# A change to a kernel

A Trainium2 kernel in raw Bass. Each change is traced through the code before it is run; then its result is given, and at the end why.

## The inputs

From the reference program:

~~~python
D_MODEL = 1024
BATCH = 1
SEQ = 512
DEPTH = 1
D_MIX = D_MODEL
D_A = D_MIX // 2
D_B = D_MIX - D_A
N_HEADS_A = 8
HEAD_DIM_A = D_A // N_HEADS_A
N_GROUPS_B = 8
GROUP_DIM_B = D_B // N_GROUPS_B
CHUNK = 128
CONV_WIDTH = 31
D_IN = 2 * D_A + 2 * D_B
D_FF = -(-8 * D_MODEL // (3 * 256)) * 256
N_MOD = 6
EPS = 1e-6
DEPTH_2 = 2
HEAD_DIM = 64
FOX_HEADS = 8
NSA_HEADS = 8
NSA_KV_GROUPS = 2
NSA_GROUP_SIZE = NSA_HEADS // NSA_KV_GROUPS
CMP_BLOCK = 32
CMP_STRIDE = 16
SLC_BLOCK = 64
N_SELECT = 16
WINDOW = 512
Q_BLOCK = 128
POOL_WINDOWS = (2, 4, 8, 16)
POOL_GROUP = D_MODEL // len(POOL_WINDOWS)
FFN_HIDDEN = -(-8 * D_MODEL // (3 * 256)) * 256
RMS_EPS = 1e-6
NEG_INF = -1e30
BIG = 1e30
N_EVEN = (DEPTH_2 + 1) // 2
N_ODD = DEPTH_2 // 2
MIX_WIDTH = (FOX_HEADS + NSA_HEADS) * HEAD_DIM
KV_DIM = NSA_KV_GROUPS * HEAD_DIM
IN_COLS = sum(IN_SIZES)
_drawn_inputs = setup_inputs
def setup_inputs(seed=0):
    out = dict(first_inputs(seed))
    for name, value in second_inputs(seed + 1).items():
        if name != "x":
            out[name + "_2"] = value
    return out
def setup_inputs(seed=0):
    import zlib
    import numpy as np
    out = dict(_drawn_inputs(seed))
    spreads = {}
    factors = {'b_in': 4.644, 'a_ln_g': 4.483, 'a_ln_b': 8.0, 'b_conv_b': 4.27, 'b_gn_b': 6.684}
    for name, (base, spread) in spreads.items():
        noise = np.random.default_rng([zlib.crc32(name.encode()), seed]).standard_normal(out[name].shape)
        drawn = base * np.exp(spread * noise) if base else spread * noise
        out[name] = __import__('jax').numpy.asarray(drawn.astype(out[name].dtype))
    for name, factor in factors.items():
        out[name] = (out[name] * factor).astype(out[name].dtype)
    return out
~~~

## The kernel

This version passes the check below. Parts that the changes do not touch are left out, as marked.

~~~python
from contextlib import ExitStack
import numpy as np
import concourse.bass as bass
from concourse import mybir
F32 = mybir.dt.float32
F32R = mybir.dt.float32r
ALU = mybir.AluOpType
ACT = mybir.ActivationFunctionType
P = 128
S = 512
D = 1024
C = D // P
TC = S // P
DA = D // 2
CA = DA // P
# ... lines 16 to 20 left out
KH = CF // 2
NH = 8
# ... lines 23 to 28 stand in the diff
          ("gn_b", 4), ("conv_b", 4), ("conv_w", 4 * TAPS), ("on_a", 4), ("on_b", 4), ("norm_g2", 64),
          ("pool_s", 8)]
COL = {}
_at = 0
for _n, _w in _SIZES:
# ... lines 34 to 44 stand in the diff
    _b += 0 if _n == "pool" else 4 * G[_n]
    _o += 8 if _n == "pool" else (2 if _n.startswith("ffo") else 4) * G[_n]
def build_program(nc, xT, vec, ada_w, w_in, w_out, ffi, ffo, ln_rows, ws, bs, att_w, att_out, bf, pe, w1, w2,
                  pool_w, f2i, f2o, outT):
    ctx = ExitStack()
    with ctx:
        def sb(name, shape, dt=F32):
            return ctx.enter_context(nc.sbuf_tensor(name, shape, dt))
        def sem(name):
            return ctx.enter_context(nc.semaphore(name))
        RAW = [sb(f"raw{i}", [P, KH * P]) for i in range(4)]
        WH = [sb(f"w_hi{i}", [P, KH * P], F32R) for i in range(2)]
        WL = [sb(f"w_lo{i}", [P, KH * P], F32R) for i in range(2)]
        X = sb("x_res", [P, C, S])
# ... lines 59 to 61 left out
        TMP2 = sb("tmp2", [P, 2, S])
        VEC = sb("vec_sb", [P, NVEC])
        MOD = sb("mod", [P, 64])
        GS = sb("gs", [P, 3, C])
        PG = sb("pool_gs", [P, C])
        CACT = sb("c_act", [P, C])
        IDN = sb("ident", [P, P])
        ONE = sb("ones", [P, P])
        STAT = sb("stat", [P, 16])
        NHALF = sb("nhalf", [P, 4])
        ACC = TMP2[:, 0, :]
# ... lines 73 to 79 stand in the diff
            U = lb("u_act", [P, CA, S])
            V = lb("v_act", [P, CA, S])
            Y = lb("y_pad", [P, CA, S + TAPS - 1])
            SIG = lb("sig", [P, S])
            CV = lb("conv", [P, CA, S])
# ... lines 85 to 88 left out
            YA = lb("ya", [P, CA, S])
            GD = lb("gd", [P, P])
            GSEL = lb("gsel", [P, 2])
            SELG = lb("selg", [GB, CA, P])
            BN = lb("bn", [P, TC, 6])
# ... lines 94 to 99 stand in the diff
            with ExitStack() as sub:
# ... lines 101 to 111 left out
            FB = lb2("fox_bias", [P, 2, 10 * P])
# ... lines 113 to 117 left out
            VF = lb2("vf", [P, S])
            VST = lb2("v_slc_tok", [P, TC, P])
            VWT = lb2("v_win_tok", [P, TC, P])
            FQ = lb2("fq", [P, S])
            FK = lb2("fk", [P, S])
            NQ = lb2("nq", [P, S])
# ... lines 124 to 136 left out
        with ExitStack() as life:
# ... lines 138 to 141 left out
            M = lb3("m_out", [P, C, S])
# ... lines 143 to 148 left out
        ld = [sem(f"raw_loaded{i}") for i in range(4)]
# ... lines 150 to 155 stand in the diff
            "const_ready", "pool_chain", "c_ready", "mod_ready"))
        store_done = sem("store_done")
        wait_held = sem("wait_held")
        x_ready = sem("x_final")
        n_ms = sem("norm_mean_square")
        n_rs = sem("norm_power")
        n_dg = sem("norm_diagonal")
        n_rb = sem("norm_broadcast")
        n_sq = sem("norm_squares")
        n_used = sem("norm_squares_summed")
        n_acc = sem("norm_running_sum")
        n_t = sem("normed_chunk")
# ... lines 168 to 187 stand in the diff
        def split_lo(n, par, s, kc):
            nc.vector.wait_ge(whi, n + 1)
            nc.vector.tensor_tensor(WL[par][:, 0:kc * P], RAW[s][:, 0:kc * P],
                                    WH[par][:, 0:kc * P].bitcast(F32), ALU.subtract).then_inc(wlo, 1)
# ... lines 192 to 204 left out
        def phase_splits(name, eng, step, evac):
            kc, nxt = kc_of(name), follow(name)
# ... lines 207 to 222 left out
        def block(n, par, kc, hi, lo, k0, bank, start, stop, ready=None):
# ... lines 224 to 239 left out
        def pe_down(name, hid_ready):
            with nc.tensor.Fori(0, G[name]) as g:
                for t in range(4):
                    if t % 2 == 0:
                        nc.tensor.wait_ge(ev[t // 2], O0[name] // 2 + g)
# ... lines 245 to 267 stand in the diff
                                    IDN[:, :].rearrange("p (i t) -> p i t", i=1).to_broadcast([P, TC, P]),
                                    STAT[:, 4:8].rearrange("p (i t) -> p i t", t=1).to_broadcast([P, TC, P]),
                                    ALU.mult).then_inc(n_dg, 1)
# ... lines 271 to 282 stand in the diff
                if shift is None:
                    nc.scalar.activation(HH[:, k0 + k, :], TMP[:, k % 2, :], ACT.Copy).then_inc(n_hi, 1)
# ... lines 285 to 287 left out
        def dve_parts(nj_, K, src, gain, k0=0, shift=None):
# ... lines 289 to 321 left out
        def act_m(nj_, name, m, b, done, gain, sqscale=None):
            nc.scalar.wait_ge(mm, done)
            nc.scalar.activation(M[:, bass.ds(m, 1), :], PS[b][:, :].rearrange("p (a s) -> p a s", a=1), ACT.Copy,
                                 scale=gain)
# ... lines 326 to 347 left out
        xs = [sem(f"x_renewed{j}") for j in range(5)]
# ... lines 349 to 368 left out
        j1 = {k: sem("p1_" + k) for k in (
            "vt", "vtc", "bn", "bna", "msv", "rsv", "ln1", "ln", "conv", "gm", "xc", "sq", "var", "v32", "sd", "rc",
            "r8t", "r8", "gb", "gx", "yb", "sp", "ya1", "ya")}
# ... lines 372 to 387 left out
        def _(sp):
# ... lines 389 to 417 stand in the diff
                        sp.wait_ge(wlo, N0[name] + 4 * g + s - 3)
                        load(s, src[bass.ds(base + 4 * g + s, 1), :, :].rearrange("a p n -> (a p) n"), width)
            sp.wait_ge(wlo, 16)
            load(0, w_out[0], C * P)
            for s in range(1, 4):
                sp.wait_ge(raw_used, 61 + s)
                load(s, w_out[s], C * P)
            stream("w_out", w_out, C * P, first=1)
            stream("ffi0", ffi, C * P)
            stream("ffo0", ffo, KH * P)
            stream("att5", att_w, C * P)
# ... lines 429 to 432 left out
            for s in range(4):
# ... lines 434 to 440 stand in the diff
            for k in range(C):
                sp.wait_ge(xs[4], k + 1)
                sp.dma_start(outT[:, k, :], X[:, k, :]).then_inc(store_done, 16)
            sp.wait_ge(store_done, 16 * C)
        @blk.gpsimd
        def _(pool):
            cnt = [0]
            def chain(ins):
                cnt[0] += 1
                ins.then_inc(pool_chain, 1)
                pool.wait_ge(pool_chain, cnt[0])
# ... lines 452 to 461 left out
            chain(pool.memset(SELG[:, :, :], 0.0))
            sg = SELG[:, :, :].rearrange("g c (h d) -> g c h d", h=2)
# ... lines 464 to 480 stand in the diff
            chain(pool.memset(W2B[:, :, :], 0.0))
# ... lines 482 to 498 left out
            chain(pool.memset(GTS[:, :, :, :], 1.0))
# ... lines 500 to 505 stand in the diff
                    for i in range(TC):
                        pool.wait_ge(a6["fb"], 8 * it + 4 * half + i + 1)
                        pool.sem_inc(wait_held, 1)
                        dst = FB[:, half, foff(i) + i * P:foff(i) + (i + 1) * P]
                        pool.affine_select(out=dst, in_=dst, compare_op=ALU.is_ge, fill=NEG, base=0,
                                           pattern=[[-1, P]], channel_multiplier=1).then_inc(a6["fbm"], 1)
            for r, q in (("r1", "q1"), ("r2", "q2")):
                pool_rsqrt(nj[r])
                if q == "q2":
                    for w in range(4):
                        chain(pool.iota(PINV[:, w, :], pattern=[[1, S]], base=1, channel_multiplier=0,
                                        allow_small_or_imprecise_dtypes=True))
# ... lines 518 to 548 stand in the diff
                if i >= 2:
                    pe_.wait_ge(j1["vtc"], i - 1)
# ... lines 551 to 560 stand in the diff
            for c in range(CA):
                pe_.wait_ge(j1["sq"], c + 1)
                for i in range(TC):
# ... lines 564 to 569 stand in the diff
                if c >= 2:
# ... lines 571 to 582 left out
            for c in range(CA):
# ... lines 584 to 593 stand in the diff
                    if t == 0:
# ... lines 595 to 607 stand in the diff
                block(N0[name] + 4 * g + t, t % 2, C, HH, HL, 0, PS[t % 2], True, True, ready)
            lin("att5", 0, 0, nj["q0"].lo)
# ... lines 610 to 645 left out
            with pe_.Fori(0, 4) as it:
# ... lines 647 to 680 left out
                def pv(x):
# ... lines 682 to 684 left out
                    bank = PS[6] if kind == "fox" else PS[7]
                    dst = bank[q, i * P:(i + 1) * P]
                    if kind == "cmp":
                        m = pe_.matmul(dst, VCT[:, q], PT[0:NCMP, x % 3, 0:P], start=True, stop=False,
                                       skip_group_check=True)
# ... lines 690 to 716 left out
            with pe_.Fori(0, G["att_out"]) as g:
                for t in range(4):
                    if t == 0:
# ... lines 720 to 737 stand in the diff
                    pe_.wait_ge(ev[mo], O0["pool"] // 2 + gr)
                    for k in range(2):
                        m = pe_.matmul(PS[mo][:, :], RAW[gr][:, (2 * mo + k) * P:(2 * mo + k + 1) * P],
                                       PIN[:, 2 * gr + k, :], start=(k == 0), stop=(k == 1))
# ... lines 742 to 767 stand in the diff
                b, c = n % 2, n // 2
# ... lines 769 to 773 left out
                elif n < 12:
# ... lines 775 to 780 stand in the diff
            for c in range(CA):
# ... lines 782 to 784 left out
                act.activation(TMP[:, c % 2, :], CV[:, c, :], ACT.Square).then_inc(j1["sq"], 1)
            act.wait_ge(j1["v32"], 1)
# ... lines 787 to 799 stand in the diff
            act_parts(nj["n2"], C, shift=lambda k: MOD[:, 24 + k:25 + k])
# ... lines 801 to 807 stand in the diff
                bank, b = PS[t % 2], t % 2
                if (g, t) == (0, 0):
                    act.wait_ge(ld_att, 16 * 7)
                    act.activation(LX, bank[0:NH, :], ACT.Identity, bias=BF[:, 0:1]).then_inc(ev[b], 1)
                    act.wait_ge(a5["abs"], 1)
                    act.activation(LE, LA, ACT.Exp, scale=-1.0).then_inc(a5["ex"], 1)
# ... lines 814 to 878 left out
            def evac6(g, t):
                act.wait_ge(mm, N0["att6"] + 4 * g + t + 1)
                bank, b = PS[t % 2], t % 2
                dst = (FQ, FK, VF, NQ)[t]
# ... lines 883 to 886 left out
            def m_phase(name, r, norm_col):
# ... lines 888 to 891 left out
                else:
                    phase_splits(name, act, act_step, lambda g, t: act_m(
# ... lines 894 to 935 stand in the diff
                c, k = taps[done[0]]
# ... lines 937 to 939 left out
                else:
                    dve.wait_ge(j1["conv"], done[0])
                    ins = dve.scalar_tensor_tensor(CV[:, c, :], Y[:, c, k:k + S], w, CV[:, c, :], ALU.mult, ALU.add)
                ins.then_inc(j1["conv"], 1)
# ... lines 944 to 950 stand in the diff
                    c = n // 2
                    dve.wait_ge(ev[1], c + 2)
                    dve.wait_ge(mm, n)
                    dve.scalar_tensor_tensor(Y[:, c, TAPS - 1:], PS[0][:, :], vcol("b_in", n - 1), SIG[:, :],
# ... lines 955 to 972 stand in the diff
            for i in range(TC):
# ... lines 974 to 976 left out
            dve.tensor_scalar(STAT[:, 8:12], MV[:, :, 1], EPS, None, ALU.add).then_inc(j1["msv"], 1)
# ... lines 978 to 982 left out
            for i in range(TC):
                dve.scalar_tensor_tensor(VT[:, i, :], VT[:, i, :], MV[:, i, 0:1], LNR[:, 0, :], ALU.subtract,
                                         ALU.mult).then_inc(j1["ln1"], 1)
            for i in range(TC):
                dve.wait_ge(j1["ln1"], i + 1)
                dve.scalar_tensor_tensor(VT[:, i, :], VT[:, i, :], STAT[:, 12 + i:13 + i], LNR[:, 1, :], ALU.mult,
                                         ALU.add).then_inc(j1["ln"], 1)
            dve.wait_ge(j1["var"], CA)
# ... lines 991 to 996 stand in the diff
            for c in range(CA):
                dve.wait_ge(j1["sp"], c + 1)
                dve.tensor_tensor(YA[:, c, :].rearrange("p (i t) -> p i t", i=TC),
                                  PS[2 + c % 2][:, :].rearrange("p (i t) -> p i t", i=TC),
                                  BS[:, c:c + 1, :].to_broadcast([P, TC, P]), ALU.add).then_inc(j1["ya1"], 1)
                dve.wait_ge(j1["ya1"], c + 1)
                dve.tensor_tensor(YA[:, c, :], YA[:, c, :], U[:, c, :], ALU.mult).then_inc(j1["ya"], 1)
# ... lines 1004 to 1018 stand in the diff
            dve.wait_ge(ff[0]["hid_lo"], CF)
# ... lines 1020 to 1026 stand in the diff
                    dve.wait_ge(xs[0], k - 1)
                dve.scalar_tensor_tensor(TMP[:, k % 2, :], X[:, k, :], GS[:, 2, k:k + 1], RB[:, :], ALU.mult,
# ... lines 1029 to 1035 stand in the diff
                done_n = N0["att5"] + 4 * g + t + 1
                if (g, t) == (0, 0):
                    dve.wait_ge(ev[0], O0["att5"] // 2 + 1)
                    dve.scalar_tensor_tensor(LA, LX, -1.0, LX, ALU.mult, ALU.max).then_inc(a5["abs"], 1)
# ... lines 1040 to 1044 left out
                elif t in (2, 3) and g == 0:
# ... lines 1046 to 1048 left out
                    src = PS[t % 2][:, :].rearrange("p (n j) -> p n j", j=16)
# ... lines 1050 to 1125 left out
            def m_phase(name, r):
                dve_clear_acc(nj[r])
                if name.startswith("ffo"):
                    phase_splits(name, dve, dve_step, lambda g, t: dve_m(nj[r], name, 2 * g + t // 2, t // 2, g) if t % 2 else None)
# ... lines 1130 to 1146 stand in the diff
            dve.reciprocal(PINV[:, :, 0:16], PINV[:, :, 0:16]).then_inc(p10["inv"], 1)
            for w in range(4):
                dve.memset(PINV[:, w, 16:S], 0.5 ** (w + 1)).then_inc(p10["inv"], 1)
            for k in range(C):
                dve.scalar_tensor_tensor(PUT[:, k, :], X[:, k, :], vcol("norm_g2", 32 + k), RB[:, :], ALU.mult,
                                         ALU.mult).then_inc(p10["u"], 1)
            for k in range(C):
# ... lines 1154 to 1164 left out
                dve.tensor_tensor(PTM[:, k % 2, :], PTM[:, k % 2, :], PINV[:, k // 2, :], ALU.mult).then_inc(p10["e"], 1)
# ... lines 1166 to 1168 left out
            for o in range(C):
# ... lines 1170 to 1184 stand in the diff
    return w.reshape(k // P, P, m // P, P).transpose(2, 1, 0, 3).reshape(m // P, P, k)
# ... lines 1186 to 1189 left out
def _layout(a):
# ... lines 1191 to 1213 left out
    ow = np.concatenate([ow[:512], ow[512:].reshape(2, 4, DH, D).transpose(1, 0, 2, 3).reshape(512, D)])
# ... lines 1215 to 1221 stand in the diff
        "att_out": _blocks(ow), "bf": a["fox_b_f_2"][0].reshape(NH, 1), "pe": a["nsa_cmp_pe_2"][0].transpose(2, 0, 1),
# ... lines 1223 to 1240 left out
~~~

## The check

Each version is built for the chip and then run in the instruction-level simulator with its race detector on. The run must end, and the outputs must be finite and agree with the reference within bounds. A version can fail by a data race, a semaphore race, a deadlock, NaN or inf, wrong values, a read of memory that it has not written, or a refusal by the build. The simulator fills memory that was never written with NaN and refuses most reads of bytes that still belong to an earlier tile.

## Change 1, to the kernel above

~~~diff
--- before.py
+++ after.py
@@ -23,6 +23,7 @@
 DH = 64
 NCMP = (S // 16) - 1
 CMPB = 32
+DVE_TAPS = 8
 EPS = 1e-6
 NEG = -1e30
 _SIZES = [("c", 8), ("ada_b", 64), ("norm1", 8), ("norm2", 8), ("normf", 8), ("b_in", 16), ("gn_g", 4),
@@ -34,11 +35,15 @@
     COL[_n] = _at
     _at += _w
 NVEC = _at
-R_ADA, R_P1 = 0, 4
+ADA_N = 8
+ADA_A = 2 * C
+ADA_B = (ADA_N - 2) * C
+R_P1 = ADA_A // 4
+EXTRA = [0, 0, ADA_B // 2 - 8, ADA_B // 2 - 8]
 G = {"w_out": 2, "ffi0": 11, "ffo0": 4, "att5": 2, "att6": 4, "att_out": 2, "ffi1": 11, "ffo1": 4,
      "pool": 1, "ffi2": 11, "ffo2": 4}
 ROUND, N0, O0 = {}, {}, {}
-_r, _b, _o = R_P1 + 16, 16, 2 + 16
+_r, _b, _o = R_P1 + 8, 16, 2 + 16
 for _n in ("w_out", "ffi0", "ffo0", "att5", "att6", "att_out", "ffi1", "ffo1", "pool", "ffi2", "ffo2"):
     ROUND[_n], N0[_n], O0[_n] = _r, _b, _o
     _r += G[_n]
@@ -73,7 +78,7 @@
         DG = TMP2[:, 1, :]
         LX, LA, LE, NG = TMP[0:NH, 0, :], TMP[0:NH, 1, :], TMP2[0:NH, 0, :], TMP2[0:3 * NH, 1, :]
         PS = [ctx.enter_context(nc.psum_tensor(f"bank{i}", [P, S], F32)) for i in range(8)]
-        NS, RB, ADA = PS[6], PS[7], PS[5]
+        NS, RB = PS[6], PS[7]
         with ExitStack() as life:
             def lb(name, shape, dt=F32):
                 return life.enter_context(nc.sbuf_tensor(name, shape, dt))
@@ -94,6 +99,7 @@
             MV = lb("mv", [P, TC, 2])
             R32 = lb("r32", [P, 3, 32])
             R8 = lb("r8", [GB, S])
+            AAC = lb("ada_acc", [P, ADA_N, D])
         with ExitStack() as life:
             def lb2(name, shape, dt=F32):
                 return life.enter_context(nc.sbuf_tensor(name, shape, dt))
@@ -150,6 +156,9 @@
         whi, wlo, mm = sem("w_hi_ready"), sem("w_lo_ready"), sem("block_multiplied")
         ev = [sem(f"bank{i}_evacuated") for i in range(2)]
         raw_used = sem("raw_block_used")
+        ada_used = sem("ada_block_added")
+        ada_mul = sem("ada_block_multiplied")
+        ada_sum = sem("ada_vector_summed")
         ld_x, ld_vec, ld_ln, ld_ws, ld_bs, ld_att = (sem(n) for n in (
             "x_loaded", "vec_loaded", "ln_loaded", "ws_loaded", "bs_loaded", "att_const_loaded"))
         const_ready, pool_chain, c_ready, mod_ready = (sem(n) for n in (
@@ -168,20 +177,21 @@
         n_hi = sem("normed_chunk_hi")
         n_lo = sem("normed_chunk_lo")
         class Norm:
-            def __init__(self, count, at):
+            def __init__(self, count, at, n_acc_):
                 self.count = count
                 self.sq, self.used, self.acc, self.t, self.hi, self.lo = at
-        kinds = (("n1", C, C, 0, C, C, C), ("na", CA, CA, 0, CA, CA, CA), ("nb", CA, CA, 0, CA, CA, CA),
-                 ("n2", C, 1, C + 1, C, C, C), ("nf", C, 1, C + 1, C, 0, 0), ("q0", C, C, 0, C, C, C),
-                 ("r1", 0, 1, C + 1, C, 0, 0), ("q1", C, C, 0, C, C, C), ("r2", 0, 1, C + 1, C, 0, 0),
-                 ("q2", C, C, 0, 0, 0, 0), ("r3", 0, 1, C + 1, C, 0, 0), ("q3", C, C, 0, C, C, C),
+                self.acc_end = at[2] + n_acc_
+        kinds = (("n1", C, 1, C - 1, C, C, C), ("na", CA, 1, CA - 1, CA, CA, CA), ("nb", CA, 1, CA - 1, CA, CA, CA),
+                 ("n2", C, 1, C + 1, C, C, C), ("nf", C, 1, C + 1, C, 0, 0), ("q0", C, 1, C - 1, C, C, C),
+                 ("r1", 0, 1, C + 1, C, 0, 0), ("q1", C, 1, C - 1, C, C, C), ("r2", 0, 1, C + 1, C, 0, 0),
+                 ("q2", C, 1, C - 1, 0, 0, 0), ("r3", 0, 1, C + 1, C, 0, 0), ("q3", C, 1, C - 1, C, C, C),
                  ("r4", 0, 1, C + 1, C, 0, 0))
         nj, at = {}, [0] * 6
         for q, (k, *counts) in enumerate(kinds):
-            nj[k] = Norm(q + 1, at)
+            nj[k] = Norm(q + 1, at, counts[2])
             at = [a + b for a, b in zip(at, counts)]
-        def split_hi(n, par, s, kc, rnd, first=False):
-            nc.scalar.wait_ge(ld[s], 16 * (rnd + 1))
+        def split_hi(n, par, s, kc, rnd, first=False, p1=False):
+            nc.scalar.wait_ge(ld[s], 16 * (rnd + 1 + (0 if p1 else EXTRA[s])))
             if not first:
                 nc.scalar.wait_ge(mm, n - 1)
             nc.scalar.activation(WH[par][:, 0:kc * P], RAW[s][:, 0:kc * P], ACT.Copy).then_inc(whi, 1)
@@ -245,23 +255,16 @@
                     nc.tensor.wait_ge(hid_ready, KH * (t % 2 + 1))
                     block(N0[name] + 4 * g + t, t % 2, KH, FH, FL, KH * (t % 2), PS[t // 2],
                           t % 2 == 0, t % 2 == 1)
-        def pe_sum_direct(nj_, K, ring):
-            for k in range(K):
-                nc.tensor.wait_ge(n_sq, nj_.sq + k + 1)
-                for i in range(TC):
-                    m = nc.tensor.matmul(NS[:, i:i + 1], ring[:, k % 2, i * P:(i + 1) * P], ONE[:, 0:1],
-                                         start=(k == 0 and i == 0), stop=(k == K - 1), skip_group_check=True)
-                m.then_inc(n_used, 1)
-        def pe_sum_acc(nj_, K):
-            nc.tensor.wait_ge(n_acc, nj_.acc + K + 1)
+        def pe_sum(nj_):
+            nc.tensor.wait_ge(n_acc, nj_.acc_end)
             for i in range(TC):
                 m = nc.tensor.matmul(NS[:, i:i + 1], ACC[:, i * P:(i + 1) * P], ONE[:, 0:1], start=True, stop=True)
             m.then_inc(n_used, 1)
         def pe_bcast(nj_):
             nc.tensor.wait_ge(n_dg, nj_.count)
             nc.tensor.matmul(RB[:, :], ONE[:, :], DG, start=True, stop=True).then_inc(n_rb, 1)
-        def dve_diag(nj_, used, width):
-            nc.vector.wait_ge(n_used, nj_.used + used)
+        def dve_diag(nj_, width):
+            nc.vector.wait_ge(n_used, nj_.used + 1)
             nc.vector.tensor_scalar(STAT[:, 0:4], NS[:, 0:4], 1.0 / width, EPS, ALU.mult, ALU.add).then_inc(n_ms, 1)
             nc.vector.wait_ge(n_rs, nj_.count)
             nc.vector.tensor_tensor(DG.rearrange("p (i t) -> p i t", i=TC),
@@ -271,12 +274,21 @@
         def pool_rsqrt(nj_):
             nc.gpsimd.wait_ge(n_ms, nj_.count)
             nc.gpsimd.tensor_tensor(STAT[:, 4:8], STAT[:, 0:4], NHALF[:, 0:4], ALU.pow).then_inc(n_rs, 1)
-        def act_squares(nj_, K, src, ready, ring):
+        def sq_p1(k):
+            return (U if k < CA else V)[:, k % CA, :]
+        def sq_m(k):
+            return M[:, k, :]
+        def act_squares(nj_, K, src, ready, dst):
             for k in range(K):
                 ready(k)
-                if k >= 2:
-                    nc.scalar.wait_ge(n_used, nj_.used + k - 1)
-                nc.scalar.activation(ring[:, k % 2, :], src(k), ACT.Square).then_inc(n_sq, 1)
+                nc.scalar.activation(dst(k), src(k), ACT.Square).then_inc(n_sq, 1)
+        def pool_sum(nj_, K, sq):
+            nc.gpsimd.wait_ge(n_sq, nj_.sq + 1)
+            for k in range(1, K):
+                nc.gpsimd.wait_ge(n_sq, nj_.sq + k + 1)
+                if k > 1:
+                    nc.gpsimd.wait_ge(n_acc, nj_.acc + k - 1)
+                nc.gpsimd.tensor_tensor(ACC, sq(k), sq(0) if k == 1 else ACC, ALU.add).then_inc(n_acc, 1)
         def act_parts(nj_, K, k0=0, shift=None):
             for k in range(K):
                 nc.scalar.wait_ge(n_t, nj_.t + k + 1)
@@ -389,29 +401,39 @@
             sp.dma_start(VEC[:, :], vec).then_inc(ld_vec, 16)
             def load(s, src, width):
                 sp.dma_start(RAW[s][:, 0:width], src).then_inc(ld[s], 16)
+            def ada_block(i):
+                return ada_w[bass.ds(i, 1), :, :].rearrange("a p n -> (a p) n")
             for s in range(4):
-                load(s, ada_w[s], C * P)
+                load(s, ada_w[s], D)
             sp.dma_start(X[:, :, :], xT).then_inc(ld_x, 16)
             with sp.Fori(1, 4) as r:
                 for s in range(4):
                     sp.wait_ge(raw_used, 4 * (r - 1) + s + 1)
-                    load(s, ada_w[bass.ds(4 * r + s, 1), :, :].rearrange("a p n -> (a p) n"), C * P)
-            sp.wait_ge(raw_used, 13)
-            load(0, w_in[0], C * P)
-            for s in range(1, 4):
-                sp.wait_ge(raw_used, 13 + s)
-                load(s, ada_w[15 + s], C * P)
+                    load(s, ada_block(4 * r + s), D)
+            for s in range(4):
+                sp.wait_ge(raw_used, ADA_A - 3 + s)
+                load(s, w_in[s] if s < 2 else ada_w[ADA_A + s - 2], D)
+            with sp.Fori(0, 7) as q:
+                for t in range(2):
+                    sp.wait_ge(wlo, 2 * q + t + 1)
+                    load(t, w_in[bass.ds(2 * q + t + 2, 1), :, :].rearrange("a p n -> (a p) n"), D)
+                    for i in range(3 * t, 3 * t + 3):
+                        sp.wait_ge(ada_used, 6 * q + i + 1)
+                        load(2 + i % 2, ada_block(6 * q + i + ADA_A + 2), D)
             sp.dma_start(LNR[:, :, :], ln_rows.rearrange("(o a) n -> o a n", o=1).to_broadcast([P, 2, DA])).then_inc(ld_ln, 16)
             sp.dma_start(WS[:, :, :], ws).then_inc(ld_ws, 16)
             for h in range(HA):
                 half = h % 2
                 sp.dma_start(BS[64 * half:64 * half + 64, h // 2, :], bs[h:h + 1, :].to_broadcast([64, P])).then_inc(ld_bs, 16)
-            with sp.Fori(1, 16) as st:
-                sp.wait_ge(wlo, st)
-                load(0, w_in[bass.ds(st, 1), :, :].rearrange("a p n -> (a p) n"), C * P)
-                for s in range(1, 4):
-                    sp.wait_ge(raw_used, 3 * st + 13 + s)
-                    load(s, ada_w[bass.ds(3 * st + 15 + s, 1), :, :].rearrange("a p n -> (a p) n"), C * P)
+            for i in range(ADA_B - 4, ADA_B):
+                sp.wait_ge(ada_used, i - 1)
+                load(2 + i % 2, ada_w[ADA_A + i], D)
+            for s in range(4):
+                if s < 2:
+                    sp.wait_ge(wlo, 15 + s)
+                else:
+                    sp.wait_ge(ada_used, ADA_B - 3 + s)
+                load(s, w_out[s], C * P)
             def stream(name, src, width, base=0, first=0):
                 with sp.Fori(first, G[name]) as g:
                     for s in range(4):
@@ -434,7 +456,7 @@
                 sp.wait_ge(wlo, N0["ffi2"] - 3 + s)
                 load(s, pool_w[s], 4 * P)
             for s in range(4):
-                sp.wait_ge(raw_used, 64 + s + 1)
+                sp.wait_ge(raw_used, ADA_A + s + 1)
                 load(s, f2i[44 + s], C * P)
             stream("ffi2", f2i, C * P, base=44, first=1)
             stream("ffo2", f2o, KH * P, base=16)
@@ -464,17 +486,28 @@
             chain(pool.affine_select(out=sg, in_=sg, compare_op=ALU.not_equal, fill=1.0, base=0,
                                      pattern=[[-2, CA], [-1, 2], [0, 64]], channel_multiplier=1))
             chain(pool.memset(Y[:, :, 0:TAPS - 1], 0.0))
+            chain(pool.memset(AAC[:, 2:, :], 0.0))
             pool.memset(ONE[:, :], 1.0).then_inc(const_ready, 1)
             for b in range(2):
                 pool.sem_inc(ev[b], 1)
+            pool_sum(nj["n1"], C, sq_p1)
+            pool_rsqrt(nj["n1"])
+            with pool.Fori(0, ADA_N - 2) as j:
+                acc = AAC[:, bass.ds(2 + j, 1), :].rearrange("p a n -> p (a n)")
+                for k in range(C):
+                    pool.wait_ge(ada_mul, 8 * j + k + 1)
+                    if k:
+                        pool.wait_ge(ada_used, 8 * j + k)
+                    pool.sem_inc(wait_held, 1)
+                    pool.tensor_tensor(acc, RAW[2 + k % 2][:, 0:D], acc, ALU.add).then_inc(ada_used, 1)
             pool.wait_ge(ld_ws, 16)
             pool.affine_select(out=WS[:, :, :], in_=WS[:, :, :], compare_op=ALU.is_ge, fill=0.0, base=0,
                                pattern=[[0, HA], [1, P]], channel_multiplier=-1).then_inc(const_ready, 1)
-            pool_rsqrt(nj["n1"])
             pool.wait_ge(j1["msv"], 1)
             pool.tensor_tensor(STAT[:, 12:16], STAT[:, 8:12], NHALF[:, :], ALU.pow).then_inc(j1["rsv"], 1)
-            pool_rsqrt(nj["na"])
-            pool_rsqrt(nj["nb"])
+            for q, sq in (("na", sq_p1), ("nb", lambda k: sq_p1(CA + k))):
+                pool_sum(nj[q], CA, sq)
+                pool_rsqrt(nj[q])
             pool_rsqrt(nj["n2"])
             pool_rsqrt(nj["nf"])
             chain(pool.memset(W1B[:, :, :, :], 0.0))
@@ -500,6 +533,7 @@
             for h in range(NH):
                 chain(pool.memset(SL[:, h:h + 1], 2.0 ** -(h + 1)))
             pool.nop().then_inc(const_ready, 1) if False else pool.memset(STAT[:, 15:16], 0.0).then_inc(const_ready, 1)
+            pool_sum(nj["q0"], C, sq_m)
             pool_rsqrt(nj["q0"])
             with pool.Fori(0, 4) as it:
                 for half in range(2):
@@ -518,31 +552,29 @@
                     for w in range(4):
                         chain(pool.tensor_scalar(PINV[:, w, :], PINV[:, w, :], float(2 ** (w + 1)), None, ALU.min))
                     pool.memset(PCS[:, :, 0:16], 0.0).then_inc(p10["z"], 1)
+                pool_sum(nj[q], C, sq_m)
                 pool_rsqrt(nj[q])
             pool_rsqrt(nj["r3"])
+            pool_sum(nj["q3"], C, sq_m)
             pool_rsqrt(nj["q3"])
             pool_rsqrt(nj["r4"])
         @blk.tensor
         def _(pe_):
-            def ada(s, col, rnd):
-                pe_.wait_ge(ld[s], 16 * (rnd + 1))
+            def ada_sums(j, bank, sem_, count):
+                pe_.wait_ge(sem_, count)
                 for k in range(C):
-                    m = pe_.matmul(ADA[:, bass.ds(col, 1)], RAW[s][:, k * P:(k + 1) * P], CACT[:, k:k + 1],
-                                   start=(k == 0), stop=(k == C - 1))
-                m.then_inc(raw_used, 1)
+                    m = pe_.matmul(bank[:, C * j + k:C * j + k + 1], AAC[:, j, k * P:(k + 1) * P], ONE[:, 0:1],
+                                   start=True, stop=True)
+                m.then_inc(ada_sum, 1)
             pe_.wait_ge(const_ready, 1)
-            pe_sum_direct(nj["n1"], C, TMP2)
-            pe_.wait_ge(c_ready, 1)
-            with pe_.Fori(0, 4) as r:
-                for s in range(4):
-                    ada(s, 4 * r + s, r)
+            pe_sum(nj["n1"])
+            for j in range(2):
+                ada_sums(j, PS[5], raw_used, C * (j + 1))
             pe_bcast(nj["n1"])
             with pe_.Fori(0, 4) as g:
                 for t in range(4):
                     pe_.wait_ge(ev[t % 2], 2 * g + t // 2 + 1)
                     block(4 * g + t, t % 2, C, HH, HL, 0, PS[t % 2], True, True, nj["n1"].lo if t == 0 else None)
-                    for s in range(1, 4):
-                        ada(s, 12 * g + 3 * t + 15 + s, 4 * g + t + 4)
             pe_.wait_ge(ev[0], 7)
             pe_.wait_ge(ev[1], 7)
             for i in range(TC):
@@ -551,10 +583,11 @@
                 for c in range(CA):
                     m = pe_.transpose(PS[2 + i % 2][:, c * P:(c + 1) * P], V[:, c, i * P:(i + 1) * P], IDN[:, :])
                 m.then_inc(j1["vt"], 1)
+            pe_.wait_ge(ev[0], 9)
+            for j in range(2, 6):
+                ada_sums(j, PS[0], ada_used, C * (j - 1))
             for c in range(CA):
                 pe_.wait_ge(j1["conv"], TAPS * (c + 1))
-                if c == 0:
-                    pe_.wait_ge(mod_ready, 4)
                 if c >= 2:
                     pe_.wait_ge(j1["xc"], c - 1)
                 pe_.matmul(PS[4 + c % 2][:, :], GD[:, :], CV[:, c, :], start=True, stop=True).then_inc(j1["gm"], 1)
@@ -564,6 +597,8 @@
                     m = pe_.matmul(NS[:, 8 * i + 2 * c:8 * i + 2 * c + 2], TMP[:, c % 2, i * P:(i + 1) * P],
                                    GSEL[:, :], start=True, stop=True)
                 m.then_inc(j1["var"], 1)
+            for j in range(6, ADA_N):
+                ada_sums(j, PS[0], ada_used, C * (j - 1))
             pe_.wait_ge(const_ready, 2)
             pe_.wait_ge(j1["ln"], TC)
             for c in range(CA):
@@ -584,10 +619,11 @@
                 if c >= 2:
                     pe_.wait_ge(j1["gx"], c - 1)
                 pe_.matmul(PS[4 + c % 2][:, :], SELG[:, c, :], R8[:, :], start=True, stop=True).then_inc(j1["gb"], 1)
-            pe_sum_direct(nj["na"], CA, TMP2)
+            pe_sum(nj["na"])
             pe_bcast(nj["na"])
-            pe_sum_direct(nj["nb"], CA, TMP2)
+            pe_sum(nj["nb"])
             pe_bcast(nj["nb"])
+            pe_.wait_ge(mod_ready, 4)
             with pe_.Fori(0, G["w_out"]) as g:
                 for t in range(4):
                     pe_.wait_ge(ev[t % 2], O0["w_out"] // 2 + 2 * g + t // 2)
@@ -595,13 +631,13 @@
                         pe_.wait_ge(n_lo, nj["na"].lo + CA)
                         pe_.wait_ge(n_lo, nj["nb"].lo + CA)
                     block(N0["w_out"] + 4 * g + t, t % 2, C, HH, HL, 0, PS[t % 2], True, True)
-            pe_sum_acc(nj["n2"], C)
+            pe_sum(nj["n2"])
             pe_bcast(nj["n2"])
             pe_phase("ffi0", HH, HL, nj["n2"].lo)
             pe_down("ffo0", ff[0]["hid_lo"])
-            pe_sum_acc(nj["nf"], C)
+            pe_sum(nj["nf"])
             pe_bcast(nj["nf"])
-            pe_sum_direct(nj["q0"], C, TMP2)
+            pe_sum(nj["q0"])
             pe_bcast(nj["q0"])
             def lin(name, g, t, ready=None):
                 pe_.wait_ge(ev[t % 2], O0[name] // 2 + 2 * g + t // 2)
@@ -720,18 +756,18 @@
                         pe_.wait_ge(a6["ol"], 8)
                     pe_.wait_ge(ev[t % 2], O0["att_out"] // 2 + 2 * g + t // 2)
                     block(N0["att_out"] + 4 * g + t, t % 2, C, AH, AL, 0, PS[t % 2], True, True)
-            pe_sum_acc(nj["r1"], C)
+            pe_sum(nj["r1"])
             pe_bcast(nj["r1"])
-            pe_sum_direct(nj["q1"], C, TMP2)
+            pe_sum(nj["q1"])
             pe_bcast(nj["q1"])
             pe_phase("ffi1", HH, HL, nj["q1"].lo)
             pe_down("ffo1", ff[1]["hid_lo"])
-            pe_sum_acc(nj["r2"], C)
+            pe_sum(nj["r2"])
             pe_bcast(nj["r2"])
-            pe_sum_direct(nj["q2"], C, TMP2)
+            pe_sum(nj["q2"])
             pe_bcast(nj["q2"])
             for gr in range(4):
-                pe_.wait_ge(ld[gr], 16 * (ROUND["pool"] + 1))
+                pe_.wait_ge(ld[gr], 16 * (ROUND["pool"] + 1 + EXTRA[gr]))
                 pe_.wait_ge(p10["in"], 2 * gr + 2)
                 for mo in range(2):
                     o = 2 * gr + mo
@@ -742,26 +778,26 @@
                     if mo == 0:
                         m.then_inc(p10["d"], 1)
                 m.then_inc(raw_used, 1)
-            pe_sum_acc(nj["r3"], C)
+            pe_sum(nj["r3"])
             pe_bcast(nj["r3"])
-            pe_sum_direct(nj["q3"], C, TMP2)
+            pe_sum(nj["q3"])
             pe_bcast(nj["q3"])
             pe_phase("ffi2", HH, HL, nj["q3"].lo)
             pe_down("ffo2", ff[2]["hid_lo"])
-            pe_sum_acc(nj["r4"], C)
+            pe_sum(nj["r4"])
             pe_bcast(nj["r4"])
         @blk.scalar
         def _(act):
             act.wait_ge(ld_vec, 16)
             act.activation(CACT[:, :], VEC[:, COL["c"]:COL["c"] + C], ACT.Silu).then_inc(c_ready, 1)
             act.wait_ge(ld_x, 16)
-            act_squares(nj["n1"], C, lambda k: X[:, k, :], lambda k: None, TMP2)
-            split_hi(0, 0, 0, C, R_P1, first=True)
+            act_squares(nj["n1"], C, lambda k: X[:, k, :], lambda k: None, sq_p1)
+            split_hi(0, 0, 0, C, R_P1, first=True, p1=True)
+            split_hi(1, 1, 1, C, R_P1, first=True, p1=True)
             act_parts(nj["n1"], C, shift=lambda k: MOD[:, k:k + 1])
-            split_hi(1, 1, 0, C, R_P1 + 1, first=True)
             for n in range(16):
                 if n < 14:
-                    split_hi(n + 2, n % 2, 0, C, R_P1 + n + 2)
+                    split_hi(n + 2, n % 2, n % 2, C, R_P1 + (n + 2) // 2, p1=True)
                 else:
                     split_hi(n + 2, n % 2, n - 14, C, ROUND["w_out"])
                 act.wait_ge(mm, n + 1)
@@ -775,6 +811,10 @@
                     act.activation(V[:, n - 8, :], PS[b][:, :], ACT.Gelu, bias=vcol("b_in", n)).then_inc(ev[b], 1)
                 else:
                     act.activation(U[:, n - 12, :], PS[b][:, :], ACT.Gelu, bias=vcol("b_in", n)).then_inc(ev[b], 1)
+                for i in range(3 * n, 3 * n + 3):
+                    act.wait_ge(ld[2 + i % 2], 16 * (R_P1 + i // 2 + 1))
+                    act.activation(RAW[2 + i % 2][:, 0:D], RAW[2 + i % 2][:, 0:D], ACT.Copy,
+                                   scale=CACT[:, i % C:i % C + 1]).then_inc(ada_mul, 1)
             for i in range(TC):
                 act.wait_ge(j1["vt"], i + 1)
                 act.activation(VT[:, i, :], PS[2 + i % 2][:, :], ACT.Copy).then_inc(j1["vtc"], 1)
@@ -787,13 +827,13 @@
             act.activation(R32[:, 1, :], R32[:, 0, :], ACT.Sqrt).then_inc(j1["sd"], 1)
             act.wait_ge(j1["r8t"], 1)
             act.activation(R8[:, :], RB[0:GB, :], ACT.Copy).then_inc(j1["r8"], 1)
-            act_squares(nj["na"], CA, lambda k: YA[:, k, :], lambda k: act.wait_ge(j1["ya"], k + 1), TMP2)
+            act_squares(nj["na"], CA, lambda k: YA[:, k, :], lambda k: act.wait_ge(j1["ya"], k + 1), sq_p1)
             act_parts(nj["na"], CA)
             for c in range(CA):
                 act.wait_ge(j1["gx"], c + 1)
                 act.activation(CV[:, c, :], CV[:, c, :], ACT.Silu, bias=vcol("gn_b", c),
                                scale=vcol("gn_g", c)).then_inc(j1["yb"], 1)
-            act_squares(nj["nb"], CA, lambda k: CV[:, k, :], lambda k: act.wait_ge(j1["yb"], k + 1), TMP2)
+            act_squares(nj["nb"], CA, lambda k: CV[:, k, :], lambda k: act.wait_ge(j1["yb"], k + 1), lambda k: sq_p1(CA + k))
             act_parts(nj["nb"], CA, k0=CA)
             phase_splits("w_out", act, act_step,
                          lambda g, t: act_gated(nj["n2"], "w_out", 4 * g + t, t % 2, 2 * g + t // 2))
@@ -801,7 +841,7 @@
             phase_splits("ffi0", act, act_step, lambda g, t: act_ffi("ffi0", ff[0], g, t))
             phase_splits("ffo0", act, act_step,
                          lambda g, t: act_gated(nj["nf"], "ffo0", 2 * g + t // 2, t // 2, g) if t % 2 else None)
-            act_squares(nj["q0"], C, lambda k: X[:, k, :], lambda k: act.wait_ge(xs[0], k + 1), TMP2)
+            act_squares(nj["q0"], C, lambda k: X[:, k, :], lambda k: act.wait_ge(xs[0], k + 1), sq_m)
             act_parts(nj["q0"], C)
             def evac5(g, t):
                 act.wait_ge(mm, N0["att5"] + 4 * g + t + 1)
@@ -894,42 +934,52 @@
                         nj[r], name, 4 * g + t, t % 2, N0[name] + 4 * g + t + 1,
                         VEC[:, bass.ds(COL["norm_g2"] + norm_col + 4 * g + t, 1)]))
             m_phase("att_out", "r1", 8)
-            act_squares(nj["q1"], C, lambda k: X[:, k, :], lambda k: act.wait_ge(xs[1], k + 1), TMP2)
+            act_squares(nj["q1"], C, lambda k: X[:, k, :], lambda k: act.wait_ge(xs[1], k + 1), sq_m)
             act_parts(nj["q1"], C)
             phase_splits("ffi1", act, act_step, lambda g, t: act_ffi("ffi1", ff[1], g, t))
             m_phase("ffo1", "r2", 24)
-            act_squares(nj["q2"], C, lambda k: X[:, k, :], lambda k: act.wait_ge(xs[2], k + 1), TMP2)
+            act_squares(nj["q2"], C, lambda k: X[:, k, :], lambda k: act.wait_ge(xs[2], k + 1), sq_m)
             for o in range(C):
                 gr, mo = divmod(o, 2)
                 if mo == 0:
                     act.wait_ge(p10["d"], gr + 1)
                 else:
-                    act.wait_ge(raw_used, 64 + gr + 1)
+                    act.wait_ge(raw_used, ADA_A + gr + 1)
                 act.activation(M[:, o, :], PS[mo][:, :], ACT.Copy, scale=PG[:, o:o + 1])
                 act.wait_ge(n_acc, nj["r3"].acc + o)
                 act.activation(TMP[:, mo, :], PS[mo][:, :], ACT.Square, scale=vcol("pool_s", o)).then_inc(ev[mo], 1)
             split_hi(N0["ffi2"], 0, 0, C, ROUND["ffi2"])
             split_hi(N0["ffi2"] + 1, 1, 1, C, ROUND["ffi2"])
-            act_squares(nj["q3"], C, lambda k: X[:, k, :], lambda k: act.wait_ge(xs[3], k + 1), TMP2)
+            act_squares(nj["q3"], C, lambda k: X[:, k, :], lambda k: act.wait_ge(xs[3], k + 1), sq_m)
             act_parts(nj["q3"], C)
             phase_splits("ffi2", act, act_step, lambda g, t: act_ffi("ffi2", ff[2], g, t))
             m_phase("ffo2", "r4", 56)
         @blk.vector
         def _(dve):
-            dve.wait_ge(const_ready, 1)
-            dve_diag(nj["n1"], C, D)
-            dve.wait_ge(ld_vec, 16)
-            dve.wait_ge(raw_used, 16)
-            dve.tensor_tensor(MOD[:, 0:16], ADA[:, 0:16], VEC[:, COL["ada_b"]:COL["ada_b"] + 16], ALU.add).then_inc(mod_ready, 1)
+            dve.memset(AAC[:, 0:2, :], 0.0).then_inc(mod_ready, 1)
             dve.wait_ge(mod_ready, 1)
+            dve.wait_ge(c_ready, 1)
+            for i in range(ADA_A):
+                dve.wait_ge(ld[i % 4], 16 * (i // 4 + 1))
+                if i:
+                    dve.wait_ge(raw_used, i)
+                j, k = divmod(i, C)
+                dve.scalar_tensor_tensor(AAC[:, j, :], RAW[i % 4][:, 0:D], CACT[:, k:k + 1], AAC[:, j, :], ALU.mult,
+                                         ALU.add).then_inc(raw_used, 1)
+                if i == ADA_A - 4:
+                    dve.wait_ge(const_ready, 1)
+                    dve_diag(nj["n1"], D)
+            split_lo(0, 0, 0, C)
+            split_lo(1, 1, 1, C)
+            dve.wait_ge(ada_sum, 2)
+            dve.tensor_tensor(MOD[:, 0:16], PS[5][:, 0:16], VEC[:, COL["ada_b"]:COL["ada_b"] + 16], ALU.add).then_inc(mod_ready, 1)
+            dve.wait_ge(mod_ready, 2)
             def gain(slot, scale0, norm):
                 return dve.scalar_tensor_tensor(GS[:, slot, :], MOD[:, scale0:scale0 + C], 1.0,
                                                 VEC[:, COL[norm]:COL[norm] + C], ALU.add, ALU.mult)
             gain(0, 8, "norm1").then_inc(mod_ready, 1)
-            dve.wait_ge(mod_ready, 2)
+            dve.wait_ge(mod_ready, 3)
             dve_parts(nj["n1"], C, lambda k: X[:, k, :], lambda k: GS[:, 0, k:k + 1], shift=lambda k: MOD[:, k:k + 1])
-            split_lo(0, 0, 0, C)
-            split_lo(1, 1, 0, C)
             taps = [(c, k) for c in range(CA) for k in range(TAPS)]
             done = [0]
             def tap():
@@ -944,7 +994,7 @@
                 done[0] += 1
             for n in range(16):
                 if n < 14:
-                    split_lo(n + 2, n % 2, 0, C)
+                    split_lo(n + 2, n % 2, n % 2, C)
                 else:
                     split_lo(n + 2, n % 2, n - 14, C)
                 if n < 8 and n % 2:
@@ -955,18 +1005,11 @@
                                              ALU.add, ALU.mult).then_inc(ev[0], 1)
                     dve.wait_ge(ev[0], c + 2)
                 if n >= 1:
-                    for _ in range(9 if n > 1 else 6):
+                    for _ in range(DVE_TAPS):
                         if done[0] < len(taps) and (n >= 7 or taps[done[0]][0] <= (n - 1) // 2):
                             tap()
             while done[0] < len(taps):
                 tap()
-            dve.wait_ge(raw_used, 64)
-            dve.tensor_tensor(MOD[:, 16:64], ADA[:, 16:64], VEC[:, COL["ada_b"] + 16:COL["ada_b"] + 64], ALU.add).then_inc(mod_ready, 1)
-            dve.tensor_tensor(PG[:, :], VEC[:, COL["pool_s"]:COL["pool_s"] + C],
-                              VEC[:, COL["norm_g2"] + 40:COL["norm_g2"] + 48], ALU.mult).then_inc(mod_ready, 1)
-            dve.wait_ge(mod_ready, 3)
-            gain(1, 32, "norm2").then_inc(mod_ready, 1)
-            gain(2, 56, "normf").then_inc(mod_ready, 1)
             for i in range(TC):
                 dve.wait_ge(j1["vtc"], i + 1)
                 dve.bn_stats(BN[:, i, :], VT[:, i, :]).then_inc(j1["bn"], 1)
@@ -991,6 +1034,13 @@
             dve.tensor_scalar(R32[:, 0, :], NS[:, 0:32], EPS, None, ALU.add).then_inc(j1["v32"], 1)
             dve.wait_ge(j1["sd"], 1)
             dve.reciprocal(R32[:, 2, :], R32[:, 1, :]).then_inc(j1["rc"], 1)
+            dve.wait_ge(ada_sum, ADA_N)
+            dve.tensor_tensor(MOD[:, 16:64], PS[0][:, 16:64], VEC[:, COL["ada_b"] + 16:COL["ada_b"] + 64], ALU.add).then_inc(mod_ready, 1)
+            dve.tensor_tensor(PG[:, :], VEC[:, COL["pool_s"]:COL["pool_s"] + C],
+                              VEC[:, COL["norm_g2"] + 40:COL["norm_g2"] + 48], ALU.mult).then_inc(mod_ready, 1)
+            dve.wait_ge(mod_ready, 5)
+            gain(1, 32, "norm2").then_inc(mod_ready, 1)
+            gain(2, 56, "normf").then_inc(mod_ready, 1)
             dve.wait_ge(ld_bs, 16 * HA)
             dve.wait_ge(ev[0], 9)
             dve.wait_ge(ev[1], 9)
@@ -1004,15 +1054,15 @@
             for c in range(CA):
                 dve.wait_ge(j1["gb"], c + 1)
                 dve.tensor_tensor(CV[:, c, :], CV[:, c, :], PS[4 + c % 2][:, :], ALU.mult).then_inc(j1["gx"], 1)
-            dve_diag(nj["na"], CA, DA)
+            dve_diag(nj["na"], DA)
             dve_parts(nj["na"], CA, lambda k: YA[:, k, :], lambda k: vcol("on_a", k))
-            dve_diag(nj["nb"], CA, DA)
+            dve_diag(nj["nb"], DA)
             dve_parts(nj["nb"], CA, lambda k: CV[:, k, :], lambda k: vcol("on_b", k), k0=CA)
             dve_clear_acc(nj["n2"])
-            dve.wait_ge(mod_ready, 6)
+            dve.wait_ge(mod_ready, 7)
             phase_splits("w_out", dve, dve_step, lambda g, t: dve_gated(
                 nj["n2"], "w_out", (4 * g + t, N0["w_out"] + 4 * g + t + 1), t % 2, 16))
-            dve_diag(nj["n2"], 1, D)
+            dve_diag(nj["n2"], D)
             dve_parts(nj["n2"], C, lambda k: X[:, k, :], lambda k: GS[:, 1, k:k + 1],
                       shift=lambda k: MOD[:, 24 + k:25 + k])
             phase_splits("ffi0", dve, dve_step, lambda g, t: dve_ffi("ffi0", ff[0], g, t))
@@ -1020,7 +1070,7 @@
             dve_clear_acc(nj["nf"])
             phase_splits("ffo0", dve, dve_step, lambda g, t: dve_gated(
                 nj["nf"], "ffo0", (2 * g + t // 2, N0["ffo0"] + 4 * g + t + 1), t // 2, 40) if t % 2 else None)
-            dve_diag(nj["nf"], 1, D)
+            dve_diag(nj["nf"], D)
             dve.wait_ge(n_rb, nj["nf"].count)
             for k in range(C):
                 if k >= 2:
@@ -1029,7 +1079,7 @@
                                          ALU.mult).then_inc(n_t, 1)
                 dve.wait_ge(n_t, nj["nf"].t + k + 1)
                 dve.tensor_scalar(X[:, k, :], TMP[:, k % 2, :], MOD[:, 48 + k:49 + k], None, ALU.add).then_inc(xs[0], 1)
-            dve_diag(nj["q0"], C, D)
+            dve_diag(nj["q0"], D)
             dve.wait_ge(xs[0], C)
             dve_parts(nj["q0"], C, lambda k: X[:, k, :], lambda k: vcol("norm_g2", k))
             def evac5(g, t):
@@ -1130,17 +1180,17 @@
                 else:
                     phase_splits(name, dve, dve_step, lambda g, t: dve_m(nj[r], name, 4 * g + t, t % 2, 2 * g + t // 2))
             m_phase("att_out", "r1")
-            dve_diag(nj["r1"], 1, D)
+            dve_diag(nj["r1"], D)
             dve_add_normed(nj["r1"], xs[1])
-            dve_diag(nj["q1"], C, D)
+            dve_diag(nj["q1"], D)
             dve.wait_ge(xs[1], C)
             dve_parts(nj["q1"], C, lambda k: X[:, k, :], lambda k: vcol("norm_g2", 16 + k))
             phase_splits("ffi1", dve, dve_step, lambda g, t: dve_ffi("ffi1", ff[1], g, t))
             dve.wait_ge(ff[1]["hid_lo"], CF)
             m_phase("ffo1", "r2")
-            dve_diag(nj["r2"], 1, D)
+            dve_diag(nj["r2"], D)
             dve_add_normed(nj["r2"], xs[2])
-            dve_diag(nj["q2"], C, D)
+            dve_diag(nj["q2"], D)
             dve.wait_ge(xs[2], C)
             dve.wait_ge(n_rb, nj["q2"].count)
             dve.wait_ge(p10["z"], 1)
@@ -1170,15 +1220,15 @@
                 dve_m(nj["r3"], "pool", o, o % 2, o // 2)
             split_lo(N0["ffi2"], 0, 0, C)
             split_lo(N0["ffi2"] + 1, 1, 1, C)
-            dve_diag(nj["r3"], 1, D)
+            dve_diag(nj["r3"], D)
             dve_add_normed(nj["r3"], xs[3])
-            dve_diag(nj["q3"], C, D)
+            dve_diag(nj["q3"], D)
             dve.wait_ge(xs[3], C)
             dve_parts(nj["q3"], C, lambda k: X[:, k, :], lambda k: vcol("norm_g2", 48 + k))
             phase_splits("ffi2", dve, dve_step, lambda g, t: dve_ffi("ffi2", ff[2], g, t))
             dve.wait_ge(ff[2]["hid_lo"], CF)
             m_phase("ffo2", "r4")
-            dve_diag(nj["r4"], 1, D)
+            dve_diag(nj["r4"], D)
             dve_add_normed(nj["r4"], xs[4])
 def _blocks(w):
     k, m = w.shape
@@ -1215,7 +1265,8 @@
     pw = a["pool_w_2"][0].reshape(4, 2, P, 2, P).transpose(0, 2, 3, 1, 4).reshape(4, P, 4 * P)
     out = {
         "xT": a["x"][0].T.reshape(C, P, S).transpose(1, 0, 2), "vec": vec,
-        "ada_w": np.concatenate([_blocks(a["ada_w"][0]), _blocks(a["ada_f_w"])]),
+        "ada_w": np.concatenate([a["ada_w"][0], a["ada_f_w"]], axis=1).reshape(C, P, ADA_N, D).transpose(
+            2, 0, 1, 3).reshape(ADA_N * C, P, D),
         "w_in": np.concatenate(order), "w_out": _blocks(a["w_out"][0]), "ffi": gu(f[:CF], f[CF:]),
         "ffo": _down(a["w_ffn_out"][0]), "ln_rows": np.stack([a["a_ln_g"][0], a["a_ln_b"][0]]),
         "ws": a["a_spatial_w"][0].transpose(2, 0, 1), "bs": a["a_spatial_b"][0], "att_w": att,
~~~

### Trace

1. The diff, in order.
 - Constants: `DVE_TAPS`, `ADA_N` = 8, `ADA_A` = 16, `ADA_B` = 48. `R_P1` stays 4, `EXTRA` = [0, 0, 16, 16], and w_out's round becomes 12.
 - The `ADA` alias of PS[5] goes. `AAC` [128, 8, 1024] F32 is new. Semaphores `ada_used`, `ada_mul`, `ada_sum` are new.
 - `Norm`, `kinds`: one `used` per norm; `acc` counts K-1 or K+1. `split_hi` gets `p1` and `EXTRA`.
 - `pe_sum`, `pool_sum`, `sq_p1` (U, V), `sq_m` (M) replace the two-slot square ring in TMP2.
 - SP: new load order for ada_w, w_in and `w_out[s]`. The pool-phase reload waits on `ADA_A + s + 1`.
 - Pool: AAC memset, sums, a loop adding 48 blocks from RAW[2] and RAW[3].
 - PE: `ada_sums` into PS[5] and PS[0], with moved waits.
 - ACT: `split_hi` on slots 0 and 1, in-place scaling of slots 2 and 3, thresholds at `ADA_A + gr + 1`.
 - DVE: 16 multiply-adds, moved MOD work, fewer taps per block, mod_ready thresholds up by one.
 - Host: ada_w is laid out in row blocks.

2. Layout of ada_w. Block 8j+k holds rows kP..kP+127 and columns 1024j..1024j+1023. AAC[:, j, :] sums W times c over k, and `ada_sums` contracts partitions with ONE into column 8j+k. MOD[:, 0:16] comes from j = 0, 1 and MOD[:, 16:64] from j = 2..7, which match bank columns 0..15 and 16..63. The mapping holds.

3. First 16 blocks. DVE trip i waits `ld[i % 4]` at 16*(i//4+1): 16 for i = 0, 32 for i = 6, 64 for i = 15. From i = 1 it waits raw_used >= i, so accumulations into AAC are ordered. Before trip 0 the memset increments mod_ready, which is waited at 1. SP reloads slot s in round r after raw_used 4(r-1)+s+1, the number of the previous user. This part closes.

4. Slots 0 and 1 in P1. Slot 0 receives four ada blocks, then w_in[0] after raw_used 13, then w_in[2], [4], ..., [14] after wlo 1, 3, ..., 13. That is 12 loads. `split_hi(2)` waits 16*(4+1+1) = 96, the sixth load; `split_hi(14)` waits 16*12, the twelfth. `split_hi(16)` asks for 16*(12+1) = 208, the thirteenth, which is the new `load(s, w_out[s], ...)`. Counts agree.

5. Slots 2 and 3. Ada block i of the second part goes to slot 2+i%2. ACT waits 16*(4+i//2+1): 80 for i = 0, 80+16*23 = 448 for i = 47. Each slot gets 4+24 = 28 loads, so 448 is reached. Loads of block i wait ada_used >= i-1, the add of block i-2. The loop q = 0..6 loads i = 2..43 and the tail 44..47. w_out[2] and w_out[3] wait 47 and 48. With EXTRA 16, w_out waits 16*(12+1+16) = 464, load 29 of the slot. This also fits.

6. Pool chain. Do accumulator adds order themselves? Within j, `if k: pool.wait_ge(ada_used, 8 * j + k)` covers the previous add, and the next j uses another slice, whose memset was chained. ada_mul 8j+k+1 covers the scaled block. Both inputs and output are SBUF F32, legal for GpSimd. Closed.

7. Squares. n1 writes U and V; pool_sum reads them before n_rs, which gates n_dg, n_rb, the normed chunks and hence the first Gelu overwrites. For na, U[k] is overwritten only after `j1["ya"]` k+1, the multiply that read U[k]. acc_end is 7 for n1: seven adds. These accesses are ordered.

8. SP after the P1 loads. The diff adds `load(s, w_out[s], C * P)` for s = 0..3. Were the previous w_out loads removed? The hunk starts at old line 389 with length 29, so it ends at 417, the `for s in range(4):` inside `stream`. Old line 418 onward is outside it, and the next hunk begins at 434 with the same offset of 22. The printed lines between therefore remain:
 `sp.wait_ge(wlo, 16)`, `load(0, w_out[0], C * P)`, `for s in range(1, 4):`, `sp.wait_ge(raw_used, 61 + s)`, `load(s, w_out[s], C * P)`.

9. Can raw_used reach 62? Removed producer: the PE `ada` function, 64 increments. New producers: DVE, 16 trips, value 16. The pool-phase matmuls give four more, to 20, and the revised thresholds `ADA_A + gr + 1` = 17..20 confirm no other increments between. So SP at s = 1 waits for 62 while the largest value ever possible is 20.

10. What follows from that wait. SP is in order, so `stream("w_out", ..., first=1)` and all later loads are never issued. Slot 0 has 14 loads through the duplicate, enough for block 20's wait of 16*14. Slot 1 has 13, but `split_hi` for block 21 (round 13, slot 1) needs 16*14 = 224 and sees 208. ACT stops there, DVE waits for whi, PE waits for the operands, and the final stores never go out. This holds on every schedule.

11. Does the duplicate `load(0, w_out[0])` also race earlier? SP reaches it after ada_used 48, whose last ACT scaling follows `split_hi(16)` on ACT's queue. `split_hi(16)` waited for the first copy, so the two DMAs are ordered. DVE's `split_lo(16)` also reads RAW[0] and signals wlo 17, while SP waits only for wlo 16. No printed wait orders that read before the rewrite. By rough timing the read finishes earlier: DVE has eight taps to run, against a block multiply, three scalings and three Pool adds on the other path. Whether the detector reports this pair is uncertain.

12. Remaining places. PS[0] takes `ada_sums` after ev[0] reaches 9, so all evacuations of the bank are done. The next PS[0] user, w_out, follows mod_ready 4, and that increment needs mod_ready >= 3 and belongs to the MOD read. mod_ready totals: 1, 2, 3, then MOD and PG give 5, gains give 7, matching the wait of 7. These close.

13. Weighing. The wait `raw_used, 61 + s` against a ceiling of 20 is certain and stops the kernel in the w_out phase. The unordered slot 0 rewrite is a possible earlier report as a data race, but it depends on the detector's view of a pair that lies apart in time. The forecast is a hang of the SP queue.

Verdict before the run: it deadlocks (chance of passing: 2 in 100).

### Result

The version deadlocked.

~~~text
DeadlockException: Deadlock detected!
simulate(): machine quiescent with 33 timeline(s) still parked — deadlock:
  core 0 I-1271: parked on SemWait { wait: SyncWait { sync_type: semaphore, id: 148, ant_name: Some("p1_vtc"), wait_mode: sem_ge_imm, wait_value: Some(1), wait_reg: None }, receive_overhead_ns: 29 }
  core 0 I-217: parked on SemWait { wait: SyncWait { sync_type: semaphore, id: 110, ant_name: Some("ada_block_added"), wait_mode: sem_ge_imm, wait_value: Some(43), wait_reg: None }, receive_overhead_ns: 0 }
  core 0 I-3681: parked on SemWait { wait: SyncWait { sync_type: semaphore, id: 100, ant_name: Some("raw_loaded0"), wait_mode: sem_ge_imm, wait_value: Some(208), wait_reg: None }, receive_overhead_ns: 4 }
  core 0 I-5346: parked on SemWait { wait: SyncWait { sync_type: semaphore, id: 104, ant_name: Some("w_hi_ready"), wait_mode: sem_ge_imm, wait_value: Some(17), wait_reg: None }, receive_overhead_ns: 7 }
[cut]
~~~

## Trying a fix

The part of the message before its cut shows a cycle. In ACT's trip `n` = 14, `split_hi(16)` waits for `raw_loaded0` at 16*(12+1) = 208, the load of `w_out[0]`. Only afterwards does that trip scale blocks 42 to 44. The change makes SP load block 44 before `w_out[0]`, behind `ada_used` 43, printed as `ada_block_added`. Thirteen blocks' worth of later work aside, trips 0 to 13 supply exactly 42 adds. DVE at `w_hi_ready` 17 and PE at `p1_vtc` 1 follow from ACT's stop. A repair must issue `w_out[0]` and `w_out[1]` on `wlo` 15 and 16 before the tail; trip 13 supplies both counts. The duplicate loads of steps 8 to 10, with their `raw_used` 62, would stop SP next, so they go too.

~~~diff
--- before.py
+++ after.py
@@ -426,12 +426,12 @@
                 half = h % 2
                 sp.dma_start(BS[64 * half:64 * half + 64, h // 2, :], bs[h:h + 1, :].to_broadcast([64, P])).then_inc(ld_bs, 16)
+            for s in range(2):
+                sp.wait_ge(wlo, 15 + s)
+                load(s, w_out[s], C * P)
             for i in range(ADA_B - 4, ADA_B):
                 sp.wait_ge(ada_used, i - 1)
                 load(2 + i % 2, ada_w[ADA_A + i], D)
-            for s in range(4):
-                if s < 2:
-                    sp.wait_ge(wlo, 15 + s)
-                else:
-                    sp.wait_ge(ada_used, ADA_B - 3 + s)
+            for s in range(2, 4):
+                sp.wait_ge(ada_used, ADA_B - 3 + s)
                 load(s, w_out[s], C * P)
             def stream(name, src, width, base=0, first=0):
@@ -440,9 +440,4 @@
                         sp.wait_ge(wlo, N0[name] + 4 * g + s - 3)
                         load(s, src[bass.ds(base + 4 * g + s, 1), :, :].rearrange("a p n -> (a p) n"), width)
-            sp.wait_ge(wlo, 16)
-            load(0, w_out[0], C * P)
-            for s in range(1, 4):
-                sp.wait_ge(raw_used, 61 + s)
-                load(s, w_out[s], C * P)
             stream("w_out", w_out, C * P, first=1)
             stream("ffi0", ffi, C * P)
~~~

`wlo` 15 and 16 need nothing from the tail, so ACT gets `raw_loaded0` 208, scales block 42, and Pool's add releases block 44. Without the duplicates slot 0 holds 13 loads and slot 2 holds 29 before the stream, as `EXTRA` expects. The remaining risk lies in phases that the deadlock hid: the new squares in `M`, whose placement rests on left-out lines, and the moved sums in PS[0]. That leaves a pass somewhat more likely than not. Chance of passing: 66 in 100.

The patched version passed the check.

The pass confirms that both loads can go before the tail and that the order then closes; the deletion was not tested alone, and the patched version was not run on a chip. The patch cures the fault and keeps the change. Block 44 now also queues behind `wlo` 16. "trip 13 supplies both counts" is false: DVE signals `wlo` 15 in trip 12. "Thirteen blocks' worth of later work aside" matches nothing in the code. That a repair must issue `w_out[1]` before the whole tail is also too strict: trip 14 brings `ada_used` to 45, enough for the loads of blocks 44 to 46, and only block 47, behind `ada_used` 46, needs trip 15 and its `split_hi(17)`. `w_out[0]` has to precede block 44, and `w_out[1]` only block 47.

## Why change 1 failed

The deciding rule comes from the code: each queue stays at an unmet wait, so a load must be issued before every wait that depends on its consumer's later work. Before the change PE's `ada` freed the ada slots, and no load ahead of `w_out[0]` needed block 16's split. The second fault's rule is that a wait above all remaining increments never ends. A chip would hang too (not run): the debugging page of the Trainium skill lists unsatisfiable semaphore waits as a cause.

The trace in hindsight. The forecast was right, but by a wrong cause. Steps 8 to 10 found a real later hang; `raw_used` peaks at 20, and the patched version drops those waits. Step 5 recounted the numbers correctly but never set the load order against ACT's order, where the cycle lies. Its "so 448 is reached" and "This also fits" are therefore false: blocks 44 to 47 are never loaded, and slots 2 and 3 stay at 26 loads (416). Step 1's "mod_ready thresholds up by one" is also false in two places, without effect on the verdict: the wait before `gain(1, 32, "norm2")` goes from 3 to 5, and PE's wait for 4 moves but keeps its value. Its "fewer taps per block" is false for `n` = 1, where the limit rises from 6 to 8; this too leaves the verdict alone. Step 10's "ACT stops there" (block 21) is false: ACT stops at block 16. Step 13's "stops the kernel in the w_out phase" is false: it stops at `n` = 14 of the input projection. Step 11's race rested on a missing wait (SP asks for `wlo` 16, the read signals 17); only its likelihood rested on guessed timing. The failing run never reached the duplicate load, so it leaves that doubt open, and the patched version has no duplicate.

To carry over. When one in-order load queue feeds two interleaved streams, walk its order against the consumer's order at the handover: each load must be issued before any wait that only its consumer's later work can satisfy, even where all load counts agree.
